# A change to a kernel

A Trainium2 kernel in raw Bass for eight cores. Each change is traced through the code before it is run; then its result is given, and at the end why.

## The inputs

From the reference program:

~~~python
D_MODEL = 1024
BATCH = 1
SEQ = 1024
DEPTH = 1
CTX_LEN = 256
GRID_W = 64
MLA_HEADS = 16
QK_NOPE = 64
QK_ROPE = 32
V_DIM = 64
Q_LORA = 256
KV_LORA = 128
ROPE_PAIRS = QK_ROPE // 4
ROPE_BASE = 10000.0
Q_BLOCK = 128
ATTN_SCALE = (QK_NOPE + QK_ROPE) ** -0.5
D_INNER = 2 * D_MODEL
SSM_HEAD_DIM = 64
SSM_HEADS = D_INNER // SSM_HEAD_DIM
SSM_GROUPS = 8
D_STATE = 128
D_CONV = 5
CHUNK = 128
CONV_DIM = D_INNER + 2 * SSM_GROUPS * D_STATE
D_FF = 4 * D_MODEL
N_MOD = 6
EPS = 1e-6
IN_SPLITS = (Q_LORA, KV_LORA, QK_ROPE, D_INNER, CONV_DIM, 2 * SSM_HEADS, D_MODEL, D_MODEL)
D_IN_PROJ = Q_LORA + KV_LORA + QK_ROPE + D_INNER + CONV_DIM + 2 * SSM_HEADS + 2 * D_MODEL
kernel_name = "hybrid_mla_ssd_dit_block"
~~~

The reference program's inputs, by name, type and shape, before any split over the cores:

~~~text
x: float32 [1, 1024, 1024]
c: float32 [1, 1024]
ctx: float32 [1, 256, 1024]
c_ctx: float32 [1024]
norm1_g: float32 [1, 1024]
norm2_g: float32 [1, 1024]
w_mod: float32 [1, 1024, 6144]
b_mod: float32 [1, 6144]
w_in: float32 [1, 1024, 8672]
q_a_g: float32 [1, 256]
w_uq: float32 [1, 256, 1536]
kv_a_g: float32 [1, 128]
w_ukv: float32 [1, 128, 2048]
qk_q_g: float32 [1, 96]
qk_k_g: float32 [1, 96]
conv_w: float32 [1, 5, 4096]
conv_b: float32 [1, 4096]
dt_bias: float32 [1, 2, 32]
a_log: float32 [1, 2, 32]
d_skip: float32 [1, 2, 32]
ssm_norm_g: float32 [1, 2048]
w_proj_a: float32 [1, 1024, 1024]
w_proj_b: float32 [1, 2048, 1024]
w_out: float32 [1, 1024, 1024]
w_mlp1: float32 [1, 1024, 4096]
w_mlp2: float32 [1, 4096, 1024]
~~~

## The kernel

This version passes the check below. Parts that the changes do not touch are left out, as marked.

~~~python
from contextlib import ExitStack
import numpy as np
import concourse.bass as bass
from concourse import mybir
F32 = mybir.dt.float32
F32R = mybir.dt.float32r
ALU = mybir.AluOpType
ACT = mybir.ActivationFunctionType
AX_X = mybir.AxisListType.X
CORES = 8
P = 128
D = 1024
KD = D // P
NLAT, NCTX = 1024, 256
NTOK = NLAT + NCTX
LT, CT = NLAT // P, NCTX // P
NT = LT + CT
OWN = CT
MIRRORED = CORES // 2
BACK_ONLY = tuple(range(OWN + 1, OWN + 1 + CORES // 2))
STATE_TILES = tuple(t for t in range(NT) if t != OWN)
HEADS, NOPE, ROPE, VD = 16, 64, 32, 64
QKD = NOPE + ROPE
PAIRS = HEADS // 2
QL, KVL = 256, 128
DI = 2 * D
SH, GROUPS, DS = 32, 8, 128
R = SH // GROUPS
HP = DI // SH
GC = DI // GROUPS
TAPS = 5
PAD = TAPS // 2
TPAD = P + 2 * PAD
FF = 4 * D
EPS = 1e-6
# ... lines 36 to 45 left out
ITEM = D
PARTS = ((0, 0), (1, 0), (0, 1))
K_IDENT, K_MASKS, K_EDGE, K_SCAN = 0, P, 5 * P, 5 * P + 2 * NT * PAD
K_ALL = K_SCAN + NT * 2
def bcast(ap, *shape):
    return ap.to_broadcast([ap.shape[0], *shape])
class Chain:
    def __init__(self, eng, sem):
        self.eng, self.sem, self.n = eng, sem, 0
# ... lines 55 to 58 left out
class Ctx:
    def __init__(self, nc, io):
        self.nc, self.io = nc, io
    def sb(self, st, name, shape, dt=F32, side="left"):
        return st.enter_context(self.nc.sbuf_tensor(name, shape, dt, side=side))
    def banks(self, st, name):
        return st.enter_context(self.nc.psum_tensor(name, [P, 8, 512], F32))
    def sem(self, name):
        return self.nc.alloc_semaphore(name=name)
def root(pool, step, out, squares, width, minus_half):
    step(pool.tensor_scalar(squares, squares, 1.0 / width, EPS, ALU.mult, ALU.add))
# ... lines 70 to 87 stand in the diff
    with ExitStack() as st:
        sb = lambda n, s, dt=F32: k.sb(st, n, s, dt)
        sem = lambda n: k.sem("n_" + n)
# ... lines 91 to 125 stand in the diff
        @block.tensor
        def _(pe):
            pe.wait_ge(acted, 1)
            def products(j):
                b, half = divmod(j, 2)
                if b >= 2 and half == 0:
# ... lines 132 to 263 stand in the diff
KV_W = KVL + ROPE
# ... lines 265 to 271 stand in the diff
JOB_GROUP = NT + 1
JOBS_PER_GROUP = 3 * len(SEGS) + 1
TURN_CUTS = ((0, 4), (4, 8), (8, NT))
SEG_ALL = TURN_ALL = (0, 1, 2)
STATE_FIRST = XW_RING
def item_of(g, what):
    return SMALL_ITEMS + CQ_ITEMS + GROUP_ITEMS * g + ("xs0", "xs1", "B", "z0", "z1").index(what)
def job_of(g, ct, seg=0):
    return JOB_GROUP + JOBS_PER_GROUP * g + len(SEGS) * ct + seg
def turn_numbers():
# ... lines 282 to 289 left out
    return {x: n for n, x in enumerate(order)}
TURN = turn_numbers()
def ssd_params(k, st):
    sb = lambda n, s: k.sb(st, n, s)
    return ([sb(n, [P, 2 * SH]) for n in ("bias", "nega")]
            + [sb("skip2", [P, 2, SH]), sb("conv", [P, GROUPS, 4, TAPS + 1]), sb("gains", [P, GROUPS, 2]), sb("gT", [P, 3]), sb("gr", [P, ROPE])])
def load_params(k, act, params, par_in):
    io = k.io
    bias, nega, skip2, conv, gains, gT, gr = params
    loads = [(dst, src.partition_broadcast(P)) for dst, src in (
# ... lines 300 to 306 stand in the diff
    ident = const[:, K_IDENT:K_IDENT + P]
    masks = const[:, K_MASKS:K_EDGE].rearrange("p (m n) -> p m n", m=4)
    edge = const[:, K_EDGE:K_SCAN].rearrange("p (s t x) -> p s t x", s=2, t=NT)
    scan = const[:, K_SCAN:K_ALL]
    N = NT * 2 * SH
# ... lines 312 to 320 stand in the diff
        ones = sb("ones", [P, P])
        skip = sb("skip", [P, SH])
        W = sb("W", [P, NT, 2, SH])
# ... lines 324 to 327 left out
        cv = sb("cv", [P, 2, NTOK])
# ... lines 329 to 335 left out
        t1 = sb("t1", [P, 2, GC])
# ... lines 337 to 341 left out
        ps = k.banks(st, "ps_ssd")
        v, m, e, l, u_t, dA = (tk[:].rearrange("p t n -> p (t n)")[:, j * N:(j + 1) * N] for j in range(6))
        cs = xw[:].rearrange("p s n -> p (s n)")[:, 0:NT * KV_W].rearrange("p (t n) -> p t n", t=NT)
        cq = xw[:].rearrange("p s n -> p (s n)")[:, NT * KV_W:NT * KV_W + QL]
        cvf = cv[:].rearrange("p a n -> p (a n)")
        ka, kb = (cvf[:, j * LT * ROPE:(j + 1) * LT * ROPE].rearrange("p (t x) -> p t x", t=LT) for j in range(2))
# ... lines 348 to 354 stand in the diff
        dve_ok, act_ok, dec_mm, tab_ok, rs_c, sc_ok, ones_ok = (
            sem(n) for n in ("dve_ok", "act_ok", "dec_mm", "tab_ok", "rs_c", "sc_ok", "ones_ok"))
        halo_ok, conv_ok, xb_ok = sem("halo_ok"), sem("conv_ok"), sem("xb_ok")
        xw_ok, st_mm, xd_ok, dtx_ok, sr_ok, h_ok = (sem(n) for n in ("xw_ok", "st_mm", "xd_ok", "dtx_ok", "sr_ok", "h_ok"))
# ... lines 359 to 362 left out
        h = (hH, hL)
        w = (wH, wL)
        def piece(i, k_rows):
            return [t[:, i % FRONT_SPLIT].rearrange("p (k n) -> p k n", k=k_rows) for t in w]
        def wait_piece_used(eng, i):
            if i == 0:
                eng.wait_ge(first_used, 1)
            elif i < SMALL_ITEMS:
                eng.wait_ge(ring_mm, NT)
            elif i < SMALL_ITEMS + CQ_ITEMS:
                eng.wait_ge(ring_mm, JOB_CQ + 1)
            else:
                g, j = divmod(i - SMALL_ITEMS - CQ_ITEMS, GROUP_ITEMS)
                if j < 3:
                    eng.wait_ge(ring_mm, job_of(g, j, len(SEGS) - 1) + 1)
# ... lines 378 to 382 left out
            return ap.rearrange("p (a q x) -> p a q x", a=R // 2, x=HP)[:, :, 0:4:3]
        def group_heads(tab, g):
            return tab[:, :, g * R:(g + 1) * R]
# ... lines 386 to 397 stand in the diff
                    load(item_of(g, what))
                if g >= 1:
                    sp.wait_ge(ring_mm, job_of(g - 1, 3) + 1)
                else:
                    norm.wait_left(sp)
                sp.dma_start(wc[:].rearrange("p k n -> p (k n)"), io["w_c"][g]).then_inc(wc_in, 16)
                for what in ("z0", "z1"):
                    load(item_of(g, what))
        @block.tensor
        def _(pe):
            def ring(n):
                if n >= 3:
                    if n - 3 < NT:
                        pe.wait_ge(dt_ev, n - 2)
                    else:
                        pe.wait_ge(ring_ev, n - 3 - NT + 1)
                return ps[:, n % 3]
# ... lines 415 to 419 left out
            def small_part(t, a, b, halves=range(2)):
                for half, kk in ((half, kk) for half in halves for kk in range(KD // 2)):
                    k_all = half * KD // 2 + kk
                    ins = pe.matmul(ps[:, t % 3, 0:SMALL_W], h[a][:, k_all, t * P:(t + 1) * P], piece(half, KD // 2)[b][:, kk],
# ... lines 424 to 449 stand in the diff
                    pe.wait_ge(lo_ok, SMALL_ITEMS + half + 1)
                    wp = piece(SMALL_ITEMS + half, KD // 2)
                    for kk in range(KD // 2):
                        k_all = half * KD // 2 + kk
                        for a, b in PARTS:
                            ins = pe.matmul(o[:, 0:QL], h[a][:, k_all, OWN * P:(OWN + 1) * P], wp[b][:, kk],
                                            start=k_all == 0 and (a, b) == PARTS[0], stop=k_all == KD - 1 and (a, b) == PARTS[-1])
                ins.then_inc(ring_mm, 1)
            def stream(g, ct, segs=SEG_ALL):
                i = item_of(g, ("xs0", "xs1", "B")[ct])
                pe.wait_ge(lo_ok, i + 1)
                wp = piece(i, KD)
                for seg in segs:
# ... lines 463 to 468 left out
                    ins.then_inc(ring_mm, 1)
            def c_own(g):
# ... lines 471 to 474 left out
                ins.then_inc(ring_mm, 1)
            def z_own(g):
# ... lines 477 to 479 left out
                for half, what in enumerate(("z0", "z1")):
                    i = item_of(g, what)
                    pe.wait_ge(lo_ok, i + 1)
                    wp = piece(i, KD // 2)
                    for kk in range(KD // 2):
                        k_all = half * KD // 2 + kk
# ... lines 486 to 498 left out
            def decays():
# ... lines 500 to 502 left out
                for d, (end, own) in enumerate(((SLOW, UP), (SUP, LOW))):
                    pe.matmul(ps[:, 6 + d, 0:NT * SH], masks[:, end], three(dA)[:, :, d], start=True, stop=False)
                    pe.matmul(ps[:, 6 + d, 0:NT * SH], ones[:], three(u_t)[:, :, d], start=False, stop=True)
                    pe.matmul(ps[:, 6 + d, NT * SH:(NT + 1) * SH], masks[:, own], three(dA)[:, OWN, d], start=True, stop=True).then_inc(dec_mm, 1)
            def turn_rows(g, ct, cuts=TURN_ALL):
                what = ("xs0", "xs1", "B")[ct]
                pe.wait_ge(xb_ok, 4 * g + ct + 1)
                row = cv[:, (3 * g + ct) % 2]
                for j in cuts:
                    t0, t1_ = TURN_CUTS[j]
                    o = turn_bank(what, g, j)
                    for t in range(t0, t1_):
                        ins = pe.transpose(o[:, (t - t0) * P:(t - t0 + 1) * P], row[:, t * P:(t + 1) * P], ident)
                    ins.then_inc(turn_mm, 1)
            def state(g, begin=0, end=len(STATE_TILES)):
                if g >= 1 and begin == 0:
                    pe.wait_ge(t1_ok, g)
                for n in range(begin, end):
# ... lines 521 to 525 left out
                    lo = GC if t in BACK_ONLY else 0
# ... lines 527 to 596 left out
        def _(act):
            step = Chain(act, chain_a)
            def hi(i):
                act.wait_ge(raw_in[i % FRONT_RAW], 16 * (i // FRONT_RAW + 1))
                if i >= FRONT_SPLIT:
                    wait_piece_used(act, i - FRONT_SPLIT)
                act.activation(wH[:, i % FRONT_SPLIT], raw[:, i % FRONT_RAW], ACT.Copy).then_inc(hi_ok, 1)
# ... lines 604 to 612 left out
            def c_in(g):
# ... lines 614 to 618 left out
            def state_out(g):
# ... lines 620 to 622 left out
                act.activation(H[:], ps[:, 6], ACT.Copy).then_inc(h_ok, 1)
            def silu(g, ct):
                act.wait_ge(conv_ok, 4 * g + ct + 1)
                row = cv[:, (3 * g + ct) % 2] if ct < 3 else cvC[:]
                act.activation(row, row, ACT.Silu).then_inc(xb_ok, 1)
            def turned(*job):
# ... lines 629 to 631 left out
            def rows_turned(g, ct, cuts=TURN_ALL):
# ... lines 633 to 639 left out
                for j in cuts:
                    t0, t1_ = TURN_CUTS[j]
                    o = turned(what, g, j)
                    act.activation(tk[:, t0:t1_, ct * P:(ct + 1) * P], o[:, 0:(t1_ - t0) * P].rearrange("p (t n) -> p t n", n=P),
                                   ACT.Copy).then_inc(turn_ev, 1)
# ... lines 645 to 650 left out
            def compressed_norm():
# ... lines 652 to 654 left out
                act.activation(ss[:, 2], ss[:, 1], ACT.Exp, scale=-0.5).then_inc(rs_c, 1)
# ... lines 656 to 678 left out
            def u_out(g):
                o = turned("u", g, 0)
                for c in range(2):
                    ins = act.activation(uT[:, 2 * g + c], o[:, c * P:(c + 1) * P], ACT.Copy, scale=gains[:, g, c:c + 1])
                ins.then_inc(turn_ev, 1)
            def z_in(g):
                act.wait_ge(z_mm, g + 1)
# ... lines 686 to 702 stand in the diff
            act.activation(nega[:], nega[:], ACT.Exp).then_inc(act_ok, 1)
            hi(3)
            hi(item_of(0, "xs0"))
# ... lines 706 to 708 left out
            act.activation(l, e, ACT.Ln, bias=1.0).then_inc(act_ok, 1)
            act.wait_ge(ring_mm, JOB_CQ + 1)
            act.activation(cq, ps[:, JOB_CQ % 3, 0:QL], ACT.Copy).then_inc(ring_ev, 1)
            act.wait_ge(ring_ev, 1)
            hi(item_of(0, "xs1"))
            hi(item_of(0, "B"))
# ... lines 715 to 761 left out
        def _(dve):
            step = Chain(dve, chain_v)
            four = lambda a: a.rearrange("p (c d h) -> p c d h", c=NT, d=2)
            def small_out(t):
                dve.wait_ge(ring_mm, t + 1)
                o = ps[:, t % 3]
                dve.tensor_copy(cs[:, t], o[:, 0:KV_W])
                dve.tensor_tensor(v[:, t * 2 * SH:(t + 1) * 2 * SH], o[:, KV_W:KV_W + 2 * SH], bias[:], ALU.add).then_inc(dt_ev, 1)
            def tables_first():
# ... lines 771 to 802 left out
                split(dve, DA[1][:], four(dA)[:, OWN], DA[0][:]).then_inc(dve_ok, 1)
            def compressed_scale():
# ... lines 805 to 811 left out
                halves = lambda a: a.rearrange("p t (x h y) -> p (t x) h y", x=2, h=2)
# ... lines 813 to 815 left out
            def tables_last():
# ... lines 817 to 819 left out
                dve.tensor_tensor(per_head(flat, 2 * NT), per_head(flat, 2 * NT), bcast(scan.unsqueeze(2), 2 * NT, SH), ALU.mult).then_inc(tab_ok, 1)
# ... lines 821 to 841 left out
            def own_masked(g):
                dve.wait_ge(cb_mm, g + 1)
                dve.tensor_tensor(cbm[:], bcast(ps[:, 3, GC:GC + P].unsqueeze(1), 2, P), masks[:, UP:LOW + 1], ALU.mult).then_inc(cbm_ok, 1)
            def own_coefficients(g):
# ... lines 846 to 853 left out
                for d in range(2):
                    ins = dve.tensor_tensor(per_head(t1[:, d]), per_head(ps[:, 6, d * GC:(d + 1) * GC]),
                                            bcast(EA[:, d, g * R:(g + 1) * R].unsqueeze(2), R, HP), ALU.mult)
                ins.then_inc(t1_ok, 1)
            def own_gated(g):
# ... lines 859 to 863 left out
                dve.tensor_tensor(quads(u[:]), y_cols(ps[:, 7]), quads(xd[:]), ALU.add).then_inc(y_read, 1)
                dve.wait_ge(y_read, g + 1)
                dve.wait_ge(z_ev, g + 1)
                dve.tensor_tensor(u[:], u[:], zs[:, g % 2], ALU.mult).then_inc(u_ok, 1)
# ... lines 868 to 910 stand in the diff
                convolve(g, 0)
                if g >= 1:
# ... lines 913 to 926 left out
        def _(pool):
            step = Chain(pool, chain_p)
            def lo(i):
                pool.wait_ge(hi_ok, i + 1)
                split(pool, wL[:, i % FRONT_SPLIT], raw[:, i % FRONT_RAW], wH[:, i % FRONT_SPLIT]).then_inc(lo_ok, 1)
            def halos(g, ct):
# ... lines 933 to 935 left out
                last, first, n = slice(P, P + PAD), slice(PAD, 2 * PAD), NT - 1
# ... lines 937 to 941 left out
                pool.tensor_tensor(pre[:, 0, PAD + P:], pre[:, 1, first], edge[:, 1, 0], ALU.mult).then_inc(halo_ok, 1)
            def halos_c(g):
                pool.wait_ge(ring_ev, job_of(g, 3) + 1 - NT)
                pool.tensor_tensor(preC[:, 0:PAD], preC[:, 0:PAD], edge[:, 0, OWN], ALU.mult)
                pool.tensor_tensor(preC[:, PAD + P:], preC[:, PAD + P:], edge[:, 1, OWN], ALU.mult).then_inc(halo_ok, 1)
# ... lines 947 to 959 left out
            def own_x(g):
                if g >= 1:
                    pool.wait_ge(y_mm, g)
                own = per_head(tk[:, OWN, 0:GC])
# ... lines 964 to 968 left out
                pool.tensor_tensor(per_head(xd[:]), own, bcast(skip[:, g * R:(g + 1) * R].unsqueeze(2), R, HP), ALU.mult).then_inc(xd_ok, 1)
            def masked(g):
                if g >= 1:
                    pool.wait_ge(seg_mm, g)
                for part in range(2):
                    for d in range(2):
                        ins = pool.tensor_tensor(per_head(sr[part][:, d]), bcast(DA[part][:, d, g * R:(g + 1) * R].unsqueeze(2), R, P),
                                                 bcast(masks[:, (UP, LOW)[d]].unsqueeze(1), R, P), ALU.mult)
                ins.then_inc(sr_ok, 1)
            def own_sum(g):
                pool.wait_ge(t1_ok, g + 1)
                pool.wait_ge(xd_ok, g + 1)
                step(pool.tensor_tensor(xd[:], xd[:], t1[:, 0], ALU.add))
                pool.tensor_tensor(xd[:], xd[:], t1[:, 1], ALU.add).then_inc(s2_ok, 1)
            def own_root(g):
# ... lines 984 to 996 stand in the diff
                    own_root(g - 2)
                if g >= 1:
# ... lines 999 to 1001 left out
                lo(item_of(g, "z0"))
# ... lines 1003 to 1005 left out
                lo(item_of(g, "z1"))
# ... lines 1007 to 1024 left out
        last.wait_own_x = wait_own_x
        last.wait_streams, last.wait_ring, last.wait_over = wait_streams, wait_ring, wait_over
# ... lines 1027 to 1029 left out
SCORE_CUTS = ((0, 4), (4, 8), (8, NT))
# ... lines 1031 to 1034 left out
PT_RING, V_RING, KN_RING = 3, 4, 2
# ... lines 1036 to 1061 left out
def attention(k, block, mixer, keep, cqT, ckvT, kr, attT, modrows, tail_raw, tail_in):
    nc, io = k.nc, k.io
    const, eps, act_c = keep["const"], keep["eps"], keep["act_c"]
    ident = const[:, K_IDENT:K_IDENT + P]
    with ExitStack() as st:
        sb = lambda n, s, dt=F32: k.sb(st, n, s, dt)
        sem = lambda n: k.sem("a_" + n)
# ... lines 1069 to 1088 left out
        ps = k.banks(st, "ps_a")
# ... lines 1090 to 1098 left out
        wkv_in, par_in, rows_in = sem("wkv_in"), sem("par_in"), sem("rows_in")
        wq_in = [sem(f"wq_in{j}") for j in range(QW // 512)]
        late_in = [sem(f"late_in{j}") for j in range(LATE_RING)]
        hi_ok, lo_p, lo_v = sem("hi_ok"), sem("lo_p"), sem("lo_v")
        job_mm, ev_a, ev_v = sem("job_mm"), sem("ev_a"), sem("ev_v")
# ... lines 1104 to 1143 left out
        def _(pe):
            def bank(*job):
# ... lines 1146 to 1156 left out
            def proj(p, j):
                o = bank("proj", p, j)
                for t in range(2):
                    c0 = (2 * j + t) * P
# ... lines 1161 to 1164 left out
            def q_turn(j):
                o = bank("qturn", j)
                for i in range(4):
                    c0 = (4 * j + i) * QKD
                    ins = pe.transpose(o[0:QKD, i * P:(i + 1) * P], qv[:, c0:c0 + QKD], ident)
                ins.then_inc(job_mm, 1)
            def turn(p, h, j):
# ... lines 1172 to 1174 left out
                t0, t1 = SCORE_CUTS[j]
# ... lines 1176 to 1267 left out
        def projected(eng, copy, p, j, sem_ev):
            o = taken(eng, "proj", p, j).rearrange("p (t n) -> p t n", t=2)
            tiles = slice(2 * j, 2 * j + 2)
# ... lines 1271 to 1584 left out
    done, counts = [], {"v": 0, "p": 0}
# ... lines 1586 to 1591 left out
def tail(k, block, mixer, att, keep, hown, uT, attT, modrows, raw_kept, raw_in):
    nc, io = k.nc, k.io
    const = keep["const"]
    ident = const[:, K_IDENT:K_IDENT + P]
    with ExitStack() as st:
        sb = lambda n, s, dt=F32: k.sb(st, n, s, dt)
        sem = lambda n: k.sem("e_" + n)
# ... lines 1599 to 1613 left out
        ps = k.banks(st, "ps_e")
        x_in, hi_ok, lo_v, lo_p, used = sem("x_in"), sem("hi_ok"), sem("lo_v"), sem("lo_p"), sem("used")
        st_hi, st_lo = sem("st_hi"), sem("st_lo")
        sig_ok, prod_a, mg_ok, turned, thi, tlo = (sem(n) for n in ("sig_ok", "prod_a", "mg_ok", "turned", "thi", "tlo"))
        x1_ok, sqr_ok, rs_ok, xn_ok = sem("x1_ok"), sem("sqr_ok"), sem("rs_ok"), sem("xn_ok")
# ... lines 1619 to 1630 left out
        def done(eng, *what):
# ... lines 1632 to 1796 left out
        def _(dve):
# ... lines 1798 to 1837 left out
            for half in range(HALVES):
# ... lines 1839 to 1842 left out
                dve.tensor_tensor(mg[:, cols], mg[:, cols], sig[:, 2 + half], ALU.add).then_inc(mg_ok, 1)
# ... lines 1844 to 1848 left out
            for half in range(HALVES):
# ... lines 1850 to 1853 left out
                dve.tensor_tensor(x1[:, cols], x1[:, cols], xo[:, cols], ALU.add).then_inc(x1_ok, 1)
# ... lines 1855 to 1859 left out
            for half in range(HALVES):
                cols = slice(half * 512, half * 512 + 512)
                dve.scalar_tensor_tensor(mg[:, cols], mg[:, cols], ss[:, 2:3], shift2[:, cols], ALU.mult, ALU.add).then_inc(xn_ok, 1)
            for half in range(HALVES):
                turned_lo(2 + half, h2[1][:, 4 * half:4 * half + 4], h2[0][:, 4 * half:4 * half + 4], half)
            def square(s):
                lo_before("w1", s, 3)
                dve.wait_ge(relu_ok, s + 1)
                if s >= 2:
                    dve.wait_ge(turned, 4 + s - 1)
                dve.tensor_tensor(hs[:, s % 2], rl[:, s % 2], rl[:, s % 2], ALU.mult).then_inc(hs_ok, 1)
# ... lines 1871 to 1879 left out
            for half in range(HALVES):
                cols = slice(half * 512, half * 512 + 512)
                step(dve.tensor_tensor(mg[:, cols], ps[:, 4 + half], gate2[:, cols], ALU.mult))
                dve.tensor_tensor(x1[:, cols], x1[:, cols], mg[:, cols], ALU.add).then_inc(out_ok, 1)
        @block.gpsimd
        def _(pool):
            step = Chain(pool, chain_p)
            norm_at = TAIL["wo", 1, 3] + NORM_AHEAD
            for n in range(len(TAIL)):
                if n == norm_at:
                    pool.wait_ge(sqr_ok, 2)
                    step(pool.tensor_tensor(ss[:, 0:1], ss[:, 0:1], ss[:, 1:2], ALU.add))
                    root(pool, step, ss[:, 2:3], ss[:, 0:1], D, keep["minus_half"]).then_inc(rs_ok, 1)
                if TAIL_LO[n][0] == "p":
                    split_lo(pool, n)
def build(nc, io):
    k = Ctx(nc, io)
    with ExitStack() as top:
        keep = {"const": k.sb(top, "const", [P, K_ALL]), "eps": k.sb(top, "eps", [P, 1]), "minus_half": k.sb(top, "minus_half", [P, 2 * NT]), "act_c": k.sb(top, "act_c", [P, KD, 2])}
        hown = k.sb(top, "hown", [P, KD, TPAD])
        cqT = k.sb(top, "cqT", [P, 2, P])
        ckvT = k.sb(top, "ckvT", [P, NTOK])
        kr = k.sb(top, "kr", [P, NT, ROPE])
        uT = k.sb(top, "uT", [P, 2 * GROUPS, P])
        params, params_in = ssd_params(k, top), k.sem("s_par_in")
# ... lines 1905 to 1912 stand in the diff
            tail_in = [k.sem(f"tail_in{j}") for j in range(TAIL_RAW)]
            att = attention(k, block, mixer, keep, cqT, ckvT, kr, attT, modrows, tail_raw, tail_in)
            tail(k, block, mixer, att, keep, hown, uT, attT, modrows, tail_raw, tail_in)
def _own_chunk(core):
    return core if core < MIRRORED else CORES - 1 - core
def _constants(core):
# ... lines 1919 to 1921 left out
    own = _own_chunk(core)
    chunk = [(own + j) % LT for j in range(LT)]
# ... lines 1924 to 1944 left out
def _pieces(a, k_rows, cols):
    rows, n = a.shape
# ... lines 1947 to 1976 left out
def _handed(x, mirrored):
# ... lines 1978 to 1982 left out
    front = [_pieces(small, KD // 2, SMALL_W), _pieces(w_in[:, 0:QL], KD // 2, QL)]
# ... lines 1984 to 1988 left out
    tiles = np.stack([np.stack([conv[2 * g], conv[2 * g + 1], conv[2 * GROUPS + g], conv[3 * GROUPS + g]], 0) for g in range(GROUPS)], 0)
# ... lines 1990 to 1995 left out
def _tokens(x, core):
    lat = x["x"][0][::-1] if core >= MIRRORED else x["x"][0]
    own = _own_chunk(core)
    return np.ascontiguousarray(np.roll(lat.reshape(LT, P, D), -own, 0).reshape(NLAT, D))
def program(inputs, nc):
# ... lines 2001 to 2003 left out
    io = {n[3:]: nc.dram_tensor(n, a.shape, F32, kind="ExternalInput").ap() for n, a in maps[0].items()}
    io["out"] = nc.dram_tensor("out_0", (P, D), F32, kind="ExternalOutput").ap()
    return maps, io
def kernel(**inputs):
# ... lines 2008 to 2010 left out
    maps, io = program(inputs, nc)
    build(nc, io)
    r = _run(nc, maps, core_ids=list(range(CORES)))
    rows = [r.results[core]["out_0"] for core in range(CORES)]
    rows = [a[::-1] if core >= MIRRORED else a for core, a in enumerate(rows)]
    return np.concatenate(rows, 0)[None]
~~~

## The check

Each version is built for the chip and then run in the instruction-level simulator with its race detector on. The run must end, and the outputs must be finite and agree with the reference within bounds. A version can fail by a data race, a semaphore race, a deadlock, NaN or inf, wrong values, a read of memory that it has not written, or a refusal by the build. The simulator fills memory that was never written with NaN and refuses most reads of bytes that still belong to an earlier tile.

## Change 1, to the kernel above

~~~diff
--- before.py
+++ after.py
@@ -70,18 +70,16 @@
     return pool.tensor_tensor(out, squares, minus_half[:, 0:out.shape[-1]], ALU.pow)
 def split(eng, lo, raw, hi):
     return eng.tensor_tensor(lo, raw, hi, ALU.subtract)
-X_RING, WM_RING = 7, 3
+X_RING, WM_RING, H_RING = 5, 3, 2
 MB = 4
 MOD_HALVES = 2 * MB
-RMS_GROUPS = tuple((t, min(t + 2, NT)) for t in range(0, NT - 4, 2)) + tuple((t, t + 1) for t in range(NT - 4, NT))
-LOADS = ("w", "x", "w", "w", "x", "w", "x", "w", "x", "w", "x", "w", "x", "w") + ("x",) * (NT - 6)
-TURNS_AFTER = {2: (0, 2), 4: (2, 4), 6: (4, 6), 7: (6, 8)}
-TURNS_LATE = range(8, NT)
+QUAD = 32
 RANGES = tuple((t, t + 2) for t in range(0, NT, 2))
-LO_POOL = 3
+TURN_BANK = 4
+LOADS = ("x", "x") + ("w",) * (MOD_HALVES - 1) + ("front", "front", "w") + ("x",) * (NT - 2)
 class Handed:
     pass
-def norm_in(k, block, keep, hH, hL, hown, load_more):
+def norm_in(k, block, keep, hH, hL, hown, load_more, raw, raw_in):
     nc, io, n_ = k.nc, k.io, Handed()
     const, eps, act_c = keep["const"], keep["eps"], keep["act_c"]
     ident = const[:, K_IDENT:K_IDENT + P]
@@ -91,35 +89,42 @@
         wm = sb("wm", [P, WM_RING, KD // 2, 512])
         junk = sb("junk", [P, D])
         xt = sb("xt", [P, X_RING, D])
-        hT = sb("hT", [P, KD, NTOK])
+        hT = sb("hT", [P, H_RING, KD, 2 * P])
         cT = sb("cT", [P, KD, 2])
+        act_w = sb("act_w", [P, KD, QUAD])
+        sel = sb("sel", [P, 2])
         bT = sb("bT", [P, 2 * KD])
         n1 = sb("n1", [P, KD])
-        mrow = sb("mrow", [2, 2, 512])
+        mrow = sb("mrow", [P, 2, 512])
         modT = sb("modT", [P, 2 * KD, 2])
         ss = sb("ss", [P, 2, NT])
         ps = k.banks(st, "ps_norm")
-        c_in, id_in, par_in, acted, eps_ok = sem("c_in"), sem("id_in"), sem("par_in"), sem("acted"), sem("eps_ok")
+        c_in, id_in, par_in, acted, set_ok = sem("c_in"), sem("id_in"), sem("par_in"), sem("acted"), sem("set_ok")
         wm_in = [sem(f"wm_in{j}") for j in range(WM_RING)]
         x_in = [sem(f"x_in{j}") for j in range(X_RING)]
-        mod_mm, row_ok, mod_turned = sem("mod_mm"), sem("row_ok"), sem("mod_turned")
+        mod_mm, row_ok, mod_turned, mod_ok = sem("mod_mm"), sem("row_ok"), sem("mod_turned"), sem("mod_ok")
         rs, xn_ok, turned, ev_a, ev_v = sem("rs"), sem("xn_ok"), sem("turned"), sem("ev_a"), sem("ev_v")
-        h_ok, hi_ok, lo_p, lo_v, own_ok = sem("h_ok"), sem("hi_ok"), sem("lo_p"), sem("lo_v"), sem("own_ok")
+        hi_ok, lo_v, own_ok, sel_ok = sem("hi_ok"), sem("lo_v"), sem("own_ok"), sem("sel_ok")
         chain_v, chain_p, sq_ok = sem("chain_v"), sem("chain_p"), sem("sq_ok")
         step_v = Chain(nc.vector, chain_v)
+        def turned_part(kt):
+            return ps[:, TURN_BANK + kt // 2, kt % 2 * 2 * P:(kt % 2 + 1) * 2 * P]
         @block.sync
         def _(sp):
             sp.dma_start(cT[:], io["cvec"]).then_inc(c_in, 16)
-            n_wm = t = 0
+            n_wm = t = n_front = 0
             for kind in LOADS:
                 if kind == "w":
                     if n_wm >= WM_RING:
                         sp.wait_ge(mod_mm, n_wm - WM_RING + 1)
                     sp.dma_start(wm[:, n_wm % WM_RING].rearrange("p k n -> p (k n)"), io["w_mod"][n_wm]).then_inc(wm_in[n_wm % WM_RING], 16)
                     n_wm += 1
+                elif kind == "front":
+                    sp.dma_start(raw[:, n_front], io["w_front"][n_front]).then_inc(raw_in[n_front], 16)
+                    n_front += 1
                 else:
                     if t >= X_RING:
-                        sp.wait_ge(turned, 2 * (t - X_RING) + 2)
+                        sp.wait_ge(turned, KD // 2 * ((t - X_RING) // 2 + 1))
                     src = io["ctx"][t * P:(t + 1) * P] if t < CT else io["x"][(t - CT) * P:(t - CT + 1) * P]
                     sp.dma_start(xt[:, t % X_RING], src).then_inc(x_in[t % X_RING], 16)
                     t += 1
@@ -132,132 +137,135 @@
                     pe.wait_ge(row_ok, b - 1)
                 pe.wait_ge(wm_in[j % WM_RING], 16 * (j // WM_RING + 1))
                 for kk in range(KD // 2):
-                    k_all = half * KD // 2 + kk
-                    mm = pe.matmul(ps[0:2, b % 2], act_c[:, k_all], wm[:, j % WM_RING, kk], start=k_all == 0, stop=k_all == KD - 1)
+                    mm = pe.matmul(ps[QUAD * kk:QUAD * (kk + 1), b % 2], act_w[:, half * KD // 2 + kk], wm[:, j % WM_RING, kk], start=half == 0, stop=half == 1)
                 mm.then_inc(mod_mm, 1)
-            def turn_tile(t):
-                pe.wait_ge(xn_ok, t + 1)
-                if t >= 2:
-                    pe.wait_ge(ev_a, t - 1)
-                    pe.wait_ge(ev_v, t - 1)
-                for h in range(2):
-                    for j in range(4):
-                        ins = pe.transpose(ps[:, 4 + 2 * (t % 2) + h, j * P:(j + 1) * P],
-                                           xt[:, t % X_RING, (4 * h + j) * P:(4 * h + j + 1) * P], ident)
-                    ins.then_inc(turned, 1)
+            def turn_pair(r):
+                pe.wait_ge(xn_ok, 2 * r + 2)
+                if r >= 1:
+                    pe.wait_ge(ev_a, r)
+                    pe.wait_ge(ev_v, r)
+                for kt in range(KD):
+                    for j, t in enumerate(range(*RANGES[r])):
+                        ins = pe.transpose(turned_part(kt)[:, j * P:(j + 1) * P], xt[:, t % X_RING, kt * P:(kt + 1) * P], ident)
+                    if kt % 2:
+                        ins.then_inc(turned, 1)
             def turn_rows(b):
                 pe.wait_ge(row_ok, b + 1)
+                if b == 0:
+                    pe.wait_ge(sel_ok, 1)
                 for c in range(4):
                     j = 4 * b + c
-                    ins = pe.transpose(ps[:, 2, 2 * j:2 * j + 2], mrow[0:2, b % 2, c * P:(c + 1) * P], ident[0:2, 0:2])
+                    ins = pe.matmul(ps[:, 2, 2 * j:2 * j + 2], mrow[:, b % 2, c * P:(c + 1) * P], sel[:], start=True, stop=True)
                 ins.then_inc(mod_turned, 1)
             for j in range(MOD_HALVES):
                 products(j)
-                if j == 1:
+                if j == 2:
                     pe.wait_ge(id_in, 16)
-                for t in range(*TURNS_AFTER.get(j, (0, 0))):
-                    turn_tile(t)
-                    if (j, t) == (MOD_HALVES - 1, 6):
-                        turn_rows(MB - 1)
+                    turn_pair(0)
                 if j >= 2 and j % 2 == 0:
                     turn_rows(j // 2 - 1)
-            n_.turn_tile = turn_tile
+            turn_rows(MB - 1)
+            n_.turn_pair = turn_pair
         @block.scalar
         def _(act):
             act.dma_start(const[:], io["const"]).then_inc(id_in, 16)
             for dst, src in ((bT[:], io["b_modT"]), (n1[:], io["norm1"])):
                 act.dma_start(dst, src).then_inc(par_in, 16)
             act.wait_ge(c_in, 16)
-            act.activation(act_c[:], cT[:], ACT.Silu).then_inc(acted, 1)
-            load_more(act)
+            act.wait_ge(set_ok, 1)
+            act.activation(act_w[:, :, 0:2], cT[:], ACT.Silu).then_inc(acted, 1)
+            act.activation(act_c[:], cT[:], ACT.Silu)
             def square(t):
                 act.wait_ge(x_in[t % X_RING], 16 * (t // X_RING + 1))
                 act.activation(junk[:], xt[:, t % X_RING], ACT.Square, accum_out=ss[:, 0, t:t + 1]).then_inc(sq_ok, 1)
                 act.wait_ge(sq_ok, t + 1)
-            def evac(t):
-                act.wait_ge(turned, 2 * t + 2)
-                act.activation(hT[:, 4:8, t * P:(t + 1) * P], ps[:, 4 + 2 * (t % 2) + 1].rearrange("p (j n) -> p j n", j=4), ACT.Copy).then_inc(ev_a, 1)
-            for t in range(0, 6, 2):
-                square(t)
-                square(t + 1)
-                evac(t)
-                evac(t + 1)
-            for t in range(6, NT - 1):
-                square(t)
-            evac(6)
-            square(NT - 1)
-            evac(7)
-            n_.evac_a = evac
+            square(0)
+            square(1)
+            load_more(act)
+            n_.square = square
         @block.vector
         def _(dve):
-            dve.memset(eps[:], EPS).then_inc(eps_ok, 1)
-            def evac(t):
-                dve.wait_ge(turned, 2 * t + 1)
-                dve.tensor_copy(hT[:, 0:4, t * P:(t + 1) * P], ps[:, 4 + 2 * (t % 2)].rearrange("p (j n) -> p j n", j=4)).then_inc(ev_v, 1)
+            dve.memset(act_w[:], 0.0).then_inc(set_ok, 1)
+            dve.memset(eps[:], EPS)
+            dve.wait_ge(id_in, 16)
+            dve.tensor_reduce(sel[:], ident.rearrange("p (j s) -> p s j", j=P // QUAD)[:, 0:2], AX_X, ALU.add).then_inc(sel_ok, 1)
             def row_out(b):
                 dve.wait_ge(mod_mm, 2 * b + 2)
                 if b >= 2:
                     dve.wait_ge(mod_turned, b - 1)
-                dve.tensor_copy(mrow[:, b % 2], ps[0:2, b % 2]).then_inc(row_ok, 1)
+                dve.tensor_copy(mrow[:, b % 2], ps[:, b % 2]).then_inc(row_ok, 1)
             def scale(t):
-                dve.wait_ge(rs, [a <= t < b for a, b in RMS_GROUPS].index(True) + 1)
+                dve.wait_ge(rs, t // 2 + 1)
                 dve.tensor_scalar(xt[:, t % X_RING], xt[:, t % X_RING], ss[:, 1, t:t + 1], None, ALU.mult).then_inc(xn_ok, 1)
-            for t in range(0, 6, 2):
-                scale(t)
-                scale(t + 1)
-                row_out(t // 2)
-                evac(t)
-                evac(t + 1)
-            scale(6)
-            scale(7)
-            row_out(MB - 1)
-            evac(6)
+            scale(0)
+            scale(1)
+            for b in range(MB):
+                row_out(b)
             dve.wait_ge(mod_turned, MB)
             dve.wait_ge(par_in, 32)
-            raw = ps[:, 2, 0:4 * KD].rearrange("p (c s) -> p c s", s=2)
-            step_v(dve.tensor_tensor(modT[:], raw, bcast(bT[:].unsqueeze(2), 2 * KD, 2), ALU.add))
+            raw_mod = ps[:, 2, 0:4 * KD].rearrange("p (c s) -> p c s", s=2)
+            step_v(dve.tensor_tensor(modT[:], raw_mod, bcast(bT[:].unsqueeze(2), 2 * KD, 2), ALU.add))
             s = modT[:, KD:]
             step_v(dve.tensor_scalar(s, s, 1.0, None, ALU.add))
-            step_v(dve.tensor_tensor(s, s, bcast(n1[:].unsqueeze(2), KD, 2), ALU.mult))
-            n_.evac_v, n_.scale = evac, scale
+            dve.tensor_tensor(s, s, bcast(n1[:].unsqueeze(2), KD, 2), ALU.mult).then_inc(mod_ok, 1)
+            n_.scale = scale
         @block.gpsimd
         def _(pool):
             step = Chain(pool, chain_p)
             step(pool.memset(keep["minus_half"][:], -0.5))
-            for a, b in RMS_GROUPS:
+            def root_pair(r):
+                a, b = RANGES[r]
                 pool.wait_ge(sq_ok, b)
                 root(pool, step, ss[:, 1, a:b], ss[:, 0, a:b], D, keep["minus_half"]).then_inc(rs, 1)
+            root_pair(0)
+            n_.root_pair = root_pair
         def columns(r):
             return slice(RANGES[r][0] * P, RANGES[r][1] * P)
-        def modulate(dve, r):
-            dve.wait_ge(ev_a, RANGES[r][1])
-            dve.wait_ge(ev_v, RANGES[r][1])
-            which = 1 if r == 0 else 0
-            for kt in range(KD):
-                ins = dve.tensor_scalar(hT[:, kt, columns(r)], hT[:, kt, columns(r)], modT[:, KD + kt, which:which + 1],
-                                        modT[:, kt, which:which + 1], ALU.mult, ALU.add)
-            ins.then_inc(h_ok, 1)
+        def which(r):
+            return 1 if r == 0 else 0
+        def evac_a(act, r):
+            act.wait_ge(mod_ok, 1)
+            if r >= H_RING:
+                act.wait_ge(lo_v, r - H_RING + 1)
+            s = which(r)
+            for bank in (0, 2):
+                act.wait_ge(turned, KD // 2 * r + bank + 1)
+                for kt in (2 * bank, 2 * bank + 1):
+                    ins = act.activation(hT[:, r % H_RING, kt], turned_part(kt), ACT.Identity, scale=modT[:, KD + kt, s:s + 1], bias=modT[:, kt, s:s + 1])
+            ins.then_inc(ev_a, 1)
+        def evac_v(dve, r):
+            dve.wait_ge(mod_ok, 1)
+            if r >= H_RING:
+                dve.wait_ge(hi_ok, r - H_RING + 1)
+            s = which(r)
+            for bank in (1, 3):
+                dve.wait_ge(turned, KD // 2 * r + bank + 1)
+                for kt in (2 * bank, 2 * bank + 1):
+                    ins = dve.tensor_scalar(hT[:, r % H_RING, kt], turned_part(kt), modT[:, KD + kt, s:s + 1], modT[:, kt, s:s + 1], ALU.mult, ALU.add)
+            ins.then_inc(ev_v, 1)
         def rounded(act, r):
-            act.wait_ge(h_ok, r + 1)
-            act.activation(hH[:, :, columns(r)], hT[:, :, columns(r)], ACT.Copy).then_inc(hi_ok, 1)
-        def left(eng, r, rows, done):
-            eng.wait_ge(hi_ok, r + 1)
-            split(eng, hL[:, rows, columns(r)], hT[:, rows, columns(r)], hH[:, rows, columns(r)]).then_inc(done, 1)
-        def own_columns(act):
-            act.activation(hown[:, :, PAD:PAD + P], hT[:, :, OWN * P:(OWN + 1) * P], ACT.Copy)
-            act.activation(hown[:, :, 0:PAD], hT[:, :, NTOK - PAD:NTOK], ACT.Copy)
-            act.activation(hown[:, :, PAD + P:], hT[:, :, (OWN + 1) * P:(OWN + 1) * P + PAD], ACT.Copy).then_inc(own_ok, 1)
+            act.wait_ge(ev_a, r + 1)
+            act.wait_ge(ev_v, r + 1)
+            own, after, before = OWN // 2, (OWN + 1) // 2, len(RANGES) - 1
+            h = hT[:, r % H_RING]
+            if r == own:
+                act.activation(hown[:, :, PAD:PAD + P], h[:, :, OWN % 2 * P:(OWN % 2 + 1) * P], ACT.Copy).then_inc(own_ok, 1)
+            if r == after:
+                c0 = (OWN + 1) % 2 * P
+                act.activation(hown[:, :, PAD + P:], h[:, :, c0:c0 + PAD], ACT.Copy).then_inc(own_ok, 1)
+            if r == before:
+                act.activation(hown[:, :, 0:PAD], h[:, :, 2 * P - PAD:], ACT.Copy).then_inc(own_ok, 1)
+            act.activation(hH[:, :, columns(r)], h, ACT.Copy).then_inc(hi_ok, 1)
+        def left(dve, r):
+            dve.wait_ge(hi_ok, r + 1)
+            split(dve, hL[:, :, columns(r)], hT[:, r % H_RING], hH[:, :, columns(r)]).then_inc(lo_v, 1)
         def wait_split(eng, r):
-            eng.wait_ge(lo_p, r + 1)
             eng.wait_ge(lo_v, r + 1)
         def wait_left(eng):
             wait_split(eng, len(RANGES) - 1)
-            eng.wait_ge(own_ok, 1)
+            eng.wait_ge(own_ok, 3)
         n_.wait_rounded = lambda eng, r: eng.wait_ge(hi_ok, r + 1)
-        n_.modulate, n_.rounded, n_.own_columns, n_.wait_split, n_.wait_left = modulate, rounded, own_columns, wait_split, wait_left
-        n_.left_v = lambda dve, r: left(dve, r, slice(LO_POOL, KD), lo_v)
-        n_.left_p = lambda pool, r: left(pool, r, slice(0, LO_POOL), lo_p)
-        n_.mod_mm, n_.turned = mod_mm, turned
+        n_.evac_a, n_.evac_v, n_.rounded, n_.left, n_.wait_split, n_.wait_left = evac_a, evac_v, rounded, left, wait_split, wait_left
         return n_
 SMALL_PARTS = ((0, 0), (0, 1), (1, 0))
 SMALL_W = 256
@@ -265,7 +273,6 @@
 SMALL_ITEMS, CQ_ITEMS, GROUP_ITEMS = 2, 2, 5
 FRONT_ITEMS = SMALL_ITEMS + CQ_ITEMS + GROUPS * GROUP_ITEMS
 FRONT_RAW, FRONT_SPLIT = 2, 3
-LO_EARLY = (1, 3, 4)
 SEGS = ((NCTX, 512), (NCTX + 512, 512), (0, NCTX))
 XW_RING = 4
 JOB_CQ = NT
@@ -300,7 +307,7 @@
         (bias[:], io["dt_bias"]), (nega[:], io["a_log"]), (skip2[:].rearrange("p d h -> p (d h)"), io["d_skip"]), (gr[:], io["k_rope_gain"]))]
     for dst, src in loads + [(conv[:], io["conv"]), (gains[:], io["ssm_gain"]), (gT[:], io["c_gain"])]:
         act.dma_start(dst, src).then_inc(par_in, 16)
-def ssd(k, block, norm, params, par_in, keep, hH, hL, hown, cqT, ckvT, kr, uT):
+def ssd(k, block, norm, params, par_in, keep, hH, hL, hown, cqT, ckvT, kr, uT, raw, raw_in, wH, wL):
     nc, io, last = k.nc, k.io, Handed()
     const, eps = keep["const"], keep["eps"]
     bias, nega, skip2, conv, gains, gT, gr = params
@@ -312,9 +319,6 @@
     with ExitStack() as st:
         sb = lambda n, s, dt=F32: k.sb(st, n, s, dt)
         sem = lambda n: k.sem("s_" + n)
-        raw = sb("raw_s", [P, FRONT_RAW, ITEM])
-        wH = sb("wsH", [P, FRONT_SPLIT, ITEM], F32R)
-        wL = sb("wsL", [P, FRONT_SPLIT, ITEM], F32R)
         xw = sb("xw", [P, XW_RING, 2 * GC])
         tk = sb("tk", [P, NT, GC + DS])
         wc = sb("wc", [P, KD, P])
@@ -348,7 +352,6 @@
         rope = cvf[:, 2 * LT * ROPE:4 * LT * ROPE].rearrange("p (a t x) -> p a t x", a=2, t=LT)
         E = EC[:, 0]
         junk = t1[:, 0]
-        raw_in = [sem(f"raw_in{j}") for j in range(FRONT_RAW)]
         wc_in, rope_in, hi_ok, lo_ok, first_used = sem("wc_in"), sem("rope_in"), sem("hi_ok"), sem("lo_ok"), sem("first_used")
         ring_mm, ring_ev, dt_ev = sem("ring_mm"), sem("ring_ev"), sem("dt_ev")
         turn_mm, turn_ev = sem("turn_mm"), sem("turn_ev")
@@ -386,12 +389,9 @@
         @block.sync
         def _(sp):
             def load(i):
-                if i >= FRONT_RAW:
-                    sp.wait_ge(lo_ok, max(2, i - FRONT_RAW + 1))
-                else:
-                    sp.wait_ge(norm.mod_mm, MOD_HALVES - 1)
+                sp.wait_ge(lo_ok, i - FRONT_RAW + 1)
                 sp.dma_start(raw[:, i % FRONT_RAW], io["w_front"][i]).then_inc(raw_in[i % FRONT_RAW], 16)
-            for i in range(SMALL_ITEMS + CQ_ITEMS):
+            for i in range(FRONT_RAW, SMALL_ITEMS + CQ_ITEMS):
                 load(i)
             for g in range(GROUPS):
                 for what in ("xs0", "xs1", "B"):
@@ -424,26 +424,28 @@
                                     start=k_all == 0 and (a, b) == SMALL_PARTS[0], stop=k_all == KD - 1 and (a, b) == SMALL_PARTS[-1])
                 return ins
             def small():
-                norm.wait_rounded(pe, 0)
-                for a, b in SMALL_PARTS[:2]:
-                    pe.wait_ge(lo_ok if b else hi_ok, SMALL_ITEMS)
-                    for t in range(*RANGES[0]):
-                        small_part(t, a, b)
-                norm.wait_split(pe, 0)
-                for t in range(*RANGES[0]):
-                    small_part(t, *SMALL_PARTS[2]).then_inc(ring_mm, 1)
-                for t in TURNS_LATE:
-                    norm.turn_tile(t)
-                for r, tiles in enumerate(RANGES[1:], 1):
+                last = len(RANGES) - 1
+                for r, (t0, t1) in enumerate(RANGES):
+                    norm.wait_rounded(pe, r)
+                    if r == 0:
+                        pe.wait_ge(lo_ok, SMALL_ITEMS)
+                    for t in (t0, t1 - 1):
+                        ring(t)
+                        if r < last or t == t0:
+                            for a, b in SMALL_PARTS[:2]:
+                                small_part(t, a, b)
+                        if t == t0 and r < last:
+                            norm.turn_pair(r + 1)
                     norm.wait_split(pe, r)
-                    for t in range(*tiles):
-                        ring(t)
-                        for halves in (((0, 1),) if t < NT - 1 else ((0,), (1,))):
+                    if r < last:
+                        for t in (t0, t1 - 1):
+                            small_part(t, *SMALL_PARTS[2]).then_inc(ring_mm, 1)
+                    else:
+                        small_part(t0, *SMALL_PARTS[2]).then_inc(ring_mm, 1)
+                        for halves in ((0,), (1,)):
                             for a, b in SMALL_PARTS:
-                                ins = small_part(t, a, b, halves)
-                            if halves == (0,):
-                                ins.then_inc(first_used, 1)
-                        ins.then_inc(ring_mm, 1)
+                                ins = small_part(t1 - 1, a, b, halves)
+                            ins.then_inc(first_used if halves == (0,) else ring_mm, 1)
             def cq_own():
                 o = ring(JOB_CQ)
                 for half in range(2):
@@ -686,17 +688,18 @@
                 if g >= 2:
                     act.wait_ge(u_ok, g - 1)
                 act.activation(zs[:, g % 2], ps[:, 3, 0:GC], ACT.Silu).then_inc(z_ev, 1)
-            act.wait_ge(norm.mod_mm, MOD_HALVES)
             hi(0)
             hi(1)
-            for n in range(3):
-                norm.rounded(act, n)
-            for t in TURNS_LATE:
-                norm.evac_a(t)
-            norm.rounded(act, 3)
-            hi(2)
-            norm.rounded(act, 4)
-            norm.own_columns(act)
+            norm.square(2)
+            norm.square(3)
+            for r in range(len(RANGES)):
+                norm.evac_a(act, r)
+                norm.rounded(act, r)
+                if r + 2 < len(RANGES):
+                    for t in range(*RANGES[r + 2]):
+                        norm.square(t)
+                if r == 2:
+                    hi(2)
             norm.wait_left(act)
             act.dma_start(rope, io["rope"]).then_inc(rope_in, 16)
             act.wait_ge(par_in, 16 * len(params))
@@ -868,43 +871,22 @@
             def own_scaled(g):
                 dve.wait_ge(rs_ok, g + 1)
                 dve.tensor_scalar(u[:], u[:], ssu[:, 1:2], None, ALU.mult).then_inc(un_ok, 1)
-            def lo(i):
-                dve.wait_ge(hi_ok, i + 1)
-                dve.wait_ge(lo_ok, i)
-                split(dve, wL[:, i % FRONT_SPLIT], raw[:, i % FRONT_RAW], wH[:, i % FRONT_SPLIT]).then_inc(lo_ok, 1)
-            norm.modulate(dve, 0)
-            norm.modulate(dve, 1)
-            norm.left_v(dve, 0)
-            lo(LO_EARLY[0])
-            norm.left_v(dve, 1)
-            norm.evac_v(7)
-            for t in TURNS_LATE:
-                norm.scale(t)
+            for r in range(len(RANGES)):
+                norm.evac_v(dve, r)
+                if r + 1 < len(RANGES):
+                    for t in range(*RANGES[r + 1]):
+                        norm.scale(t)
+                if r >= 1:
+                    for t in range(*RANGES[r - 1]):
+                        small_out(t)
+                norm.left(dve, r)
+            for t in range(*RANGES[-1]):
+                small_out(t)
             dve.wait_ge(par_in, 16 * len(params))
-            norm.modulate(dve, 2)
-            dve.wait_ge(norm.turned, 2 * NT)
-            for t in range(0, 2):
-                small_out(t)
-            norm.modulate(dve, 3)
-            norm.left_v(dve, 2)
-            for t in range(2, 4):
-                small_out(t)
-            norm.left_v(dve, 3)
-            for t in TURNS_LATE:
-                norm.evac_v(t)
-            norm.modulate(dve, 4)
-            for t in range(4, 6):
-                small_out(t)
-            norm.left_v(dve, 4)
-            for t in range(6, NT):
-                if t == NT - 1:
-                    lo(LO_EARLY[1])
-                small_out(t)
             norm.wait_left(dve)
             dve.memset(ones[:], 1.0).then_inc(ones_ok, 1)
             dve.memset(pre[:, 0, 0:PAD], 0.0)
             dve.memset(pre[:, 1, PAD + P:], 0.0).then_inc(pads, 1)
-            lo(LO_EARLY[2])
             tables_first()
             compressed_scale()
             for g in range(GROUPS):
@@ -984,13 +966,10 @@
                 pool.wait_ge(usq_ok, g + 1)
                 root(pool, step, ssu[:, 1:2], ssu[:, 0:1], GC, keep["minus_half"]).then_inc(rs_ok, 1)
             lo(0)
-            for n in range(len(RANGES)):
-                norm.left_p(pool, n)
-                if n == 3:
-                    pool.wait_ge(lo_ok, 2)
-                    lo(2)
-            pool.wait_ge(lo_ok, LO_EARLY[-1] + 1)
-            for i in range(LO_EARLY[-1] + 1, SMALL_ITEMS + CQ_ITEMS + 3):
+            lo(1)
+            for r in range(1, len(RANGES)):
+                norm.root_pair(r)
+            for i in range(SMALL_ITEMS, SMALL_ITEMS + CQ_ITEMS + 3):
                 lo(i)
             for g in range(GROUPS):
                 if g >= 2:
@@ -1905,8 +1884,11 @@
         with nc.Block() as block:
             with ExitStack() as st:
                 hH, hL = (k.sb(st, n, [P, KD, NTOK], F32R) for n in ("hTH", "hTL"))
-                norm = norm_in(k, block, keep, hH, hL, hown, lambda act: load_params(k, act, params, params_in))
-                mixer = ssd(k, block, norm, params, params_in, keep, hH, hL, hown, cqT, ckvT, kr, uT)
+                raw = k.sb(st, "raw_s", [P, FRONT_RAW, ITEM])
+                raw_in = [k.sem(f"s_raw_in{j}") for j in range(FRONT_RAW)]
+                wH, wL = (k.sb(st, n, [P, FRONT_SPLIT, ITEM], F32R) for n in ("wsH", "wsL"))
+                norm = norm_in(k, block, keep, hH, hL, hown, lambda act: load_params(k, act, params, params_in), raw, raw_in)
+                mixer = ssd(k, block, norm, params, params_in, keep, hH, hL, hown, cqT, ckvT, kr, uT, raw, raw_in, wH, wL)
             attT = k.sb(top, "attT", [P, PAIRS, P], side="right")
             modrows = k.sb(top, "modrows", [P, LATE, 512], side="right")
             tail_raw = k.sb(top, "tail_raw", [P, RAW_KEPT, ITEM], side="right")
~~~

### Trace

1. Hunks in diff order.
- Constants: `X_RING` 7→5, `H_RING` 2, `QUAD` 32, `TURN_BANK` 4, new `LOADS` with two "front" loads.
- `norm_in` tensors: `hT` becomes a two-slot ring; `act_w` and `sel` are new; `mrow` spans P partitions. Semaphores `set_ok`, `mod_ok`, `sel_ok` appear; `lo_p`, `h_ok`, `eps_ok` go.
- Sync loads: x slots wait on `turned`; the front pieces go to the shared `raw`.
- PE: four 32-column tiles per modulation half, `turn_pair` over banks 4 to 7, `turn_rows` by matmul with `sel`.
- ACT, DVE, Pool parts: squares, scales, roots by pair; modulation merged into evacuation.
- `small()`, the ssd load waits, the ACT loop, the DVE loop and the Pool start are rewritten.
- `raw`, `wH`, `wL`, `raw_in` move to `build`.

2. Space, in fp32 words per partition. Top tensors: 700+1+20+16+1056+256+1280+320+2048 = 5697, plus params 435 = 6132. `hH`, `hL` add 20480; `raw`, `wH`, `wL` add 8192: 34804. Norm: 6144+1024+5120+4096+16+256+2+16+8+1024+32+20 = 17758. Total 52562 words = 210248 bytes against about 208 KiB. The roughly 2,600 bytes left cover alignment of some thirty tensors. The ssd total is unchanged, because the three tensors only moved outward.

3. Does the tiled modulation compute the same row? `ps[QUAD * kk:QUAD * (kk + 1), b % 2]` receives `act_w[:, half * KD // 2 + kk]`, with start at half 0 and stop at half 1. Each quadrant sees two products (k = kk and 4+kk). By the Trainium skill's PSUM page, a start clears bits only over its bank and the quadrants written, so quadrant 1's start leaves quadrant 0's sum alone. Columns 2 to 31 of `act_w` are zero from `dve.memset(act_w[:], 0.0)`, ordered by `set_ok` before ACT and by `acted` before PE. `sel[p, s]` sums `ident[p, 32j+s]` over j, which is 1 where p % 32 == s. The matmul of `mrow` with `sel` adds the four partial rows. `sel_ok` guards its first read. Values hold.

4. Row banks: products(4) waits `row_ok` 1, products(6) waits 2; `row_out(2)` waits `mod_turned` 1, given after j=2, and `row_out(3)` waits 2, given after j=4. No cycle. Bank 2 is read into `modT` before `mod_ok`; ssd's first use of bank 2 (t=2) follows `wait_rounded(pe, 1)`, which descends from `mod_ok`. Closed.

5. The x ring: t=5 and 6 wait `turned` 4, t=7 and 8 wait 8, t=9 waits 12. They replace tiles 0,1 (pair 0), 2,3 (pair 1) and 4 (pair 2). Each pair gives four increments at odd kt. All match.

6. Turn banks: ACT reads bank 4 at `turned` 4r+1 and bank 6 at 4r+3; DVE reads bank 5 at 4r+2 and bank 7 at 4r+4. Pair r starts after `ev_a` r and `ev_v` r. No bank is shared between engines at once.

7. `hT` ring: at r=2, ACT waits `lo_v` 1 and so slot 0's DVE read is over; DVE waits `hi_ok` 1, after ACT's read, and its own `left(0)` is covered by its wait for `turned` 10, since `turn_pair(2)` waited `ev_v` 2, which DVE gives after `left(0)`. At r=4, both wait for 3. The `hown` copies precede the `hi_ok` increment of the same r on ACT. `own_ok` reaches 3: two at r=1 (tiles 2 and 3), one at r=4. Closed.

8. Could the interleaved loops deadlock? r=0: ACT does hi(0), hi(1), square 2, 3, evac_a(0), rounded(0). Pool does lo(0), lo(1), then root_pair(1) on `sq_ok` 4. DVE does evac_v(0), scale 2, 3, left(0). PE issues tile 0's parts and turn_pair(1) on `xn_ok` 4, then tile 1's parts, then waits `lo_v` 1 and gives `ring_mm` 1, 2. r=1: ring(3) waits `dt_ev` 1, from small_out(0), which DVE issues at r=1 after scale 4, 5 (`rs` 3, `sq_ok` 6, squared after rounded(0)). r=4: ring(8) waits `dt_ev` 6, from small_out(5) at DVE's r=3; ring(9) waits 7, from small_out(6) at r=4, whose `ring_mm` 7 came at PE's r=3. Nothing cycles.

9. Aliasing: ssd's `xw` (words 0 to 2047) and `tk` (2048 to 5887) fall on `wm` (0 to 6143). `small_out` writes `cs` and `v` there after `ring_mm` t+1, and PE finished reading `wm` before any ring product. `wc` reaches `junk`, but its load follows `norm.wait_left(sp)`; `own_ok` 3 is after the last square on ACT. Pool passes lo(3) only after hi(3), which ACT issues after `norm.wait_left(act)`. Closed.

10. Front pieces: raw 0 and 1 are loaded in norm, `load(2)` waits `lo_ok` 1, `load(3)` waits 2, and hi(2) wants `raw_in[0]` at 32. Only Pool now increments `lo_ok` in this stretch. Counts agree.

11. What does `small_out` read? `dve.tensor_tensor(v[...], o[:, KV_W:KV_W + 2 * SH], bias[:], ALU.add)`. `bias` is written by `act.dma_start(dst, src).then_inc(par_in, 16)` in `load_params`, issued by `load_more(act)` after square(1). Before the change, `dve.wait_ge(par_in, 16 * len(params))` stood ahead of `small_out(0)`. In the new DVE order, small_out(0) and (1) run in the loop at r=1, the last pair after the loop, and only then comes `dve.wait_ge(par_in, 16 * len(params))`. All ten reads of `bias` precede it.

12. Is that read ordered some other way? DVE's earlier `dve.wait_ge(par_in, 32)` is norm's own semaphore (`sem("par_in")`), counting `bT` and `n1`. The params' semaphore is `k.sem("s_par_in")`. ACT waits on it only after its r loop and `norm.wait_left(act)`. The `ring_mm` chain passes through PE, whose waits here are `hi_ok`, `lo_ok`, `lo_v`, `xn_ok`, `ev_a`, `ev_v` and `dt_ev`; none carries the params loads. The DMA page says only the full semaphore count shows landed data; here, issue from the same queue as the earlier loads of `bT` and `n1`, for which DVE waited, does not show that the later load of `bias` has landed. The DMA write of `bias` and DVE's read are therefore unordered.

13. `act_c` now has no increment of its own, but later ACT increments follow it on a strict FIFO queue, and attention comes much later. No fault there.

14. Weighing: arithmetic, rings, banks, space and progress close. One fault stands: DVE reads `bias` with no wait on its load. In time the load has probably landed, since it is small and issued early, so NaN is unlikely; but no edge exists on any schedule, which the race detector should report. The forecast is a data race on `bias`, at the first `small_out`.

Verdict before the run: it fails with a data race (chance of passing: 5 in 100).

### Result

The version failed with a data race.

~~~text
RaceCondition: Single-core race (core 0)
READ(bias) without proper synchronization with prior op WRITE(bias) that updates s_par_in to 16, but this READ only waited on s_par_in >= 0. The prior op is SDMA packets on HWDGE queue of Activation (qActDynamicHW) engines 0,1,2,3,4,5,6,7,8,9,10,11,12,13,14,15 (#3 on engine 0).
Prior Instruction I-182 : ACT DMACopy wait:S[n_sq_ok]>=2 out=[dt.float32@bias_set:[[64, 128], [1, 64]]] in=[dt.float32@in_dt_bias_set:[[0, 128], [1, 64]]] queue=qActDynamicHW mode=Copy oob_is_err=True cce_op=AluOpType.bypass single_packet=False ant_dge_precooked=True  update:S[s_par_in]+=16
Current Instruction I-4372 : DVE TensorTensor out=[dt.float32@tk_set:[[3840, 128], [1, 64]]] in=[dt.float32@ps_ssd_set+160:[[4096, 128], [1, 64]], dt.float32@bias_set:[[64, 128], [1, 64]]] op=AluOpType.add  update:S[s_dt_ev]++1
~~~

## Trying a fix

Steps 11 and 12 found this fault: READ(bias) by I-4372 is the add in small_out, and I-182 is the load counted by s_par_in, of which the read had waited for 0. The moved wait can precede the DVE loop; there it covers all ten reads.

~~~diff
--- before.py
+++ after.py
@@ -872,4 +872,5 @@
                 dve.wait_ge(rs_ok, g + 1)
                 dve.tensor_scalar(u[:], u[:], ssu[:, 1:2], None, ALU.mult).then_inc(un_ok, 1)
+            dve.wait_ge(par_in, 16 * len(params))
             for r in range(len(RANGES)):
                 norm.evac_v(dve, r)
@@ -883,5 +884,4 @@
             for t in range(*RANGES[-1]):
                 small_out(t)
-            dve.wait_ge(par_in, 16 * len(params))
             norm.wait_left(dve)
             dve.memset(ones[:], 1.0).then_inc(ones_ok, 1)
~~~

The seven parameter loads add 16 each, so the wait for 112 orders every one before small_out(0). ACT issues them after square(1), before anything that depends on evac_v, so the earlier wait closes no cycle. The later DVE reads of the tables stay behind it. No space changes. The remaining risk is a second race in the rewritten loops, hidden by this first report; the traced rings and counts make that less likely than a pass. Chance of passing: 84 in 100.

The patched version passed the check.

The run confirms that the wait for 112 before the loop closes the race, and that no second fault was hidden behind the first in the simulator; the patched version was not run on a chip. The patch cures the fault. It orders more than the adds need: `evac_v(0)` and the loop's first scales and splits now wait for the parameters too, while `scale(0)` and `scale(1)` stand before the wait. By the code, a wait just ahead of `small_out(0)`, at r = 1, would also do (not run).

## Why change 1 failed

The deciding rule is on the Trainium skill's DMA page: only the full completion count shows that the data has landed. Before the change, the wait for all seven parameter loads stood ahead of the first `small_out` on DVE's own queue, and that protected the adds.

A chip has the same missing order and could add stale `bias` bytes. The load is issued much earlier, so it has likely landed by then (not run).

The trace in hindsight. The forecast was right. Steps 11 and 12 decided it, and they hold: the run reported the buffer and the first read that they name.

Recounted: 52562 words, or 210248 bytes, with about 2,600 left; `turned` waits of 4, 8 and 12; `dt_ev` waits of 6 and 7 for ring(8) and ring(9).

The patched version differs from the failing one only in where this wait stands, so its pass settles the doubts of steps 2 to 10 and 13 for the simulator. Step 9 took the base addresses from allocation order, which no printed line fixes.

To carry over. When a consumer is moved earlier into an interleaved loop, list the waits that stood ahead of it on its engine. Each one that still orders what the consumer reads or overwrites must precede its first call, unless another chain of waits or an explicit drain gives that order. One that no longer orders such an access may go: the old `dve.wait_ge(norm.turned, 2 * NT)` ahead of `small_out(0)` held back the writes of `cs` and `v` over `xt`; with `raw`, `wH` and `wL` moved outward these fall on `wm` instead, so it could be dropped, and the patched version passed. Match semaphores by the object created, since two scopes may both call theirs `par_in`.
